# A change to a kernel

A Trainium2 kernel in Tile. Each change is traced through the code before it is run; then its result is given, and at the end why.

## The inputs

From the reference program:

~~~python
D_MODEL = 1024
BATCH = 1
SEQ = 512
DEPTH = 2
N_MIXERS = 4
EPS = 1e-6
D_FF = 2816
REL_BUCKETS = 32
REL_MAX_DIST = 2048
REL_HEADS = 8
A_HEADS = 8
A_HEAD_DIM = D_MODEL // A_HEADS
IDX_HEADS = 8
IDX_DIM = 64
TOPK_MAX = 256
Q_BLOCK = 128
A_SPLITS = (D_MODEL, 2 * D_MODEL, 3 * D_MODEL,
            3 * D_MODEL + IDX_HEADS * IDX_DIM,
            3 * D_MODEL + IDX_HEADS * IDX_DIM + IDX_DIM)
A_IN = 3 * D_MODEL + IDX_HEADS * IDX_DIM + IDX_DIM + IDX_HEADS
B_CHUNK = 128
B_HALF = 3 * D_MODEL
B_GROUPS = 8
C_KERNEL = 31
D_PAIRS = ((128, 1), (512, 4), (2048, 16))
D_NGROUPS = len(D_PAIRS)
D_HEADS = 8
D_HEAD_DIM = 64
D_BLOCK = 128
D_SPAN = D_BLOCK * max(dil for _, dil in D_PAIRS)
D_IN = 3 * D_NGROUPS * D_HEADS * D_HEAD_DIM
D_OUT = D_HEADS * D_HEAD_DIM
kernel_name = "hybrid_interleaved_dsa_gmlp_conv_dilated"
_drawn_inputs = setup_inputs
def setup_inputs(seed: int = 0) -> dict:
    key = jax.random.key(seed)
    ks = jax.random.split(key, 32)
    nrm = lambda k, shape, s: jax.random.normal(k, shape, jnp.float32) * s
    nA, nB, nC, nD = n_uses(0), n_uses(1), n_uses(2), n_uses(3)
    D = D_MODEL
    return {
        "x": nrm(ks[0], (BATCH, SEQ, D), 1.0),
        "norm_g": 1.0 + nrm(ks[1], (DEPTH, 3, D), 0.05),
        "final_g": 1.0 + nrm(ks[2], (D,), 0.05),
        "ffn_w_in": nrm(ks[3], (DEPTH, 2, D, 2 * D_FF), D ** -0.5),
        "ffn_w_out": nrm(ks[4], (DEPTH, 2, D_FF, D), D_FF ** -0.5),
        "rel_table": nrm(ks[5], (REL_BUCKETS, REL_HEADS), 0.5),
        "a_w_in": nrm(ks[6], (nA, D, A_IN), D ** -0.5),
        "a_w_out": nrm(ks[7], (nA, D, D), D ** -0.5),
        "b_w_in": nrm(ks[8], (nB, D, 2 * B_HALF), D ** -0.5),
        "b_b_in": nrm(ks[9], (nB, 2 * B_HALF), 0.02),
        "b_ln_g": 1.0 + nrm(ks[10], (nB, B_HALF), 0.05),
        "b_ln_b": nrm(ks[11], (nB, B_HALF), 0.02),
        "b_w_sp": nrm(ks[12], (nB, B_GROUPS, B_CHUNK, B_CHUNK), B_CHUNK ** -0.5),
        "b_b_sp": 1.0 + nrm(ks[13], (nB, B_GROUPS, B_CHUNK), 0.05),
        "b_w_out": nrm(ks[14], (nB, B_HALF, D), B_HALF ** -0.5),
        "c_w_pw1": nrm(ks[15], (nC, D, 2 * D), D ** -0.5),
        "c_b_pw1": nrm(ks[16], (nC, 2 * D), 0.02),
        "c_w_dw": nrm(ks[17], (nC, C_KERNEL, D), C_KERNEL ** -0.5),
        "c_b_dw": nrm(ks[18], (nC, D), 0.02),
        "c_ln_g": 1.0 + nrm(ks[19], (nC, D), 0.05),
        "c_ln_b": nrm(ks[20], (nC, D), 0.02),
        "c_w_pw2": nrm(ks[21], (nC, D, D), D ** -0.5),
        "c_b_pw2": nrm(ks[22], (nC, D), 0.02),
        "d_w_in": nrm(ks[23], (nD, D, D_IN), D ** -0.5),
        "d_w_out": nrm(ks[24], (nD, D_OUT, D), D_OUT ** -0.5),
    }
def setup_inputs(seed=0):
    import zlib
    import numpy as np
    out = dict(_drawn_inputs(seed))
    spreads = {}
    factors = {'b_b_in': 3.843, 'b_ln_g': 3.371, 'b_ln_b': 8.0, 'b_b_sp': 3.186}
    for name, (base, spread) in spreads.items():
        noise = np.random.default_rng([zlib.crc32(name.encode()), seed]).standard_normal(out[name].shape)
        drawn = base * np.exp(spread * noise) if base else spread * noise
        out[name] = __import__('jax').numpy.asarray(drawn.astype(out[name].dtype))
    for name, factor in factors.items():
        out[name] = (out[name] * factor).astype(out[name].dtype)
    return out
~~~

## The kernel

This version passes the check below. Parts that the changes do not touch are left out, as marked.

~~~python
import itertools
import math
from contextlib import ExitStack
import numpy as np
import concourse.bass as bass
import concourse.tile as tile
from concourse import mybir
from concourse.masks import make_identity
from concourse._compat import with_exitstack
F32 = mybir.dt.float32
F32R = mybir.dt.float32r
I32 = mybir.dt.int32
AF = mybir.ActivationFunctionType
ALU = mybir.AluOpType
PSUM = bass.MemoryType.PSUM
P = 128
D = 1024
S = 512
KD = D // P
NT = S // P
DFF = 2816
EPS = 1e-6
HEADS = 8
IDX_HEADS = 8
IDX_DIM = 64
TOPK = 128
BUCKETS = 32
MAX_DIST = 2048
BH = 3072
NBH = BH // P
GROUPS = 8
GT = NBH // GROUPS
MAGIC = float(0x5F3759DF)
NOT_CAUSAL = -3.0e38
TAKEN = -3.3e38
MASKED = -3.0e38
LOAD = 8
HALF = S // 2
PLAIN = 4
CHUNKS = (2, 4, 3)
FFN_PLAN = "P" * 8 + "SS" + "P" * 8 + "SSSS" + "P" * 8 + "SSS" + "P" * 6
PLAN = FFN_PLAN + "P" * 37 + FFN_PLAN + FFN_PLAN + "P" * 72 + FFN_PLAN
LAST = 2 * CHUNKS[-1]
WARM = 24
N_LOADS = sum(4 if k == "S" else 1 for k in PLAN)
N_PIECES = N_LOADS * LOAD
TBW = 640
class WeightStream:
    RINGS = {"raw": 4, "r22": 2, "w": 3, "x": 2}
    FORMS = 7
# ... lines 51 to 64 left out
        self.raw, self.conv = {}, {}
# ... lines 66 to 68 left out
        self.current, self.at_unit, self.at = -1, -1, LOAD
# ... lines 70 to 74 left out
    def _free(self, ring, below):
        used, n = self.used[ring], self.RINGS[ring]
        return len(used) < n or used[-n] < below
    def _load_to(self, n, between=None):
        while self.loaded < min(n, N_LOADS):
# ... lines 80 to 83 left out
            if ring == "r22":
                t = self.spool.tile([P, LOAD * P], F32, tag="r22", bufs=2, name=f"raw{i}")
            else:
                t = self.pool.tile([P, LOAD * P], F32, tag="raw", bufs=4, name=f"raw{i}")
            self.used[ring].append(last)
            if between is None:
                self.nc.sync.dma_start(t, self.dram[i])
            else:
                half = LOAD // 2 * P
                self.nc.sync.dma_start(t[:, :half], self.dram[i, :, :half])
                between()
                self.nc.sync.dma_start(t[:, half:], self.dram[i, :, half:])
            self.raw[i] = t
            self.loaded += 1
    def _parts(self, u, ring):
        if ring is None:
            self.conv[u] = self.extra
            return self.extra
        pool = self.pool if ring == "w" else self.spool
        hi = pool.tile([P, LOAD * P], F32R, tag=ring + "hi", bufs=self.RINGS[ring], name=f"whi{u}")
        lo = pool.tile([P, LOAD * P], F32R, tag=ring + "lo", bufs=self.RINGS[ring], name=f"wlo{u}")
        self.used[ring].append(u)
        self.conv[u] = (hi, lo)
        return hi, lo
    def _split(self, src, hi, lo, s=slice(0, LOAD * P)):
        self.nc.scalar.activation(hi[:, s], src[:, s], AF.Copy)
        self.lo_engine.tensor_tensor(lo[:, s], src[:, s], hi[:, s].bitcast(F32), op=ALU.subtract)
    def start(self, between):
        self._load_to(1, between)
    def first_half(self):
        hi, lo = self._parts(0, "w")
        self._split(self.raw[0], hi, lo, slice(0, LOAD // 2 * P))
        self.converted = 1
    def _prepare(self, u):
# ... lines 118 to 131 left out
        if f in (1, 2):
            t = self.spool.tile([P, LOAD * P], F32, tag="wsum", bufs=2, name=f"wsum{u}")
# ... lines 134 to 169 left out
    def _next(self):
        if self.current < self.at_unit + 1:
            self.current = self.at_unit + 1
        u = self.at_unit = self.current
        if u and self.units[u][0] == "P":
            self._convert_to(u + 1 + min(4, u + 1))
        if self.converted <= u:
            self._convert_to(u + 1)
        assert self.converted > u
        return u
    def ahead(self):
        self.current = self.at_unit + 1
        self._convert_to(self.current + 5)
# ... lines 183 to 195 left out
    def form(self, f, specs):
        assert self.at == LOAD
        u = self._next()
        assert self.units[u][0] == "F" and self.units[u][2] == f
        if f == 0:
            self.specs += specs
        return self.conv[u]
    def background_until(self, done):
        while not done():
            self.background.pop(0)()
@with_exitstack
def tile_trunk(ctx: ExitStack, tc, specs_out, xT, wst, gT, gl, rel, onehot, bu, bv, lng, lnb, wspT, bsp, out):
    nc = tc.nc
    const = ctx.enter_context(tc.tile_pool(name="const", bufs=1))
    wpool = ctx.enter_context(tc.tile_pool(name="wpool", bufs=1))
    small = ctx.enter_context(tc.tile_pool(name="small", bufs=1))
    psum = ctx.enter_context(tc.tile_pool(name="psum", bufs=1, space=PSUM))
    dram = ctx.enter_context(tc.tile_pool(name="dram", bufs=1, space=bass.MemoryType.DRAM))
    ctx.enter_context(tc.manual_schedule())
    counter = [0]
    def uname(s):
        counter[0] += 1
        return f"{s}_{counter[0]}"
    def pad(pool, size):
        pool.tile([P, size // 4], F32, name=uname("pad"))
    W = WeightStream(nc, wpool, wst)
    mm = nc.tensor.matmul
    def bank(tag="acc"):
        return psum.tile([P, 512], F32, tag=tag, bufs=4, name=uname(tag))
    H = [const.tile([P, S], F32, name=f"h{j}") for j in range(KD)]
    pad(const, 480)
    XH = [const.tile([P, S], F32R, name=f"xh{j}") for j in range(KD)]
    XL = [const.tile([P, S], F32R, name=f"xl{j}") for j in range(KD)]
    pad(const, 32)
    pad(small, 64)
    g_sb = const.tile([P, 7, KD], F32, name="g_sb")
    nc.scalar.dma_start(g_sb, gT)
    W.start(lambda: nc.sync.dma_start(H[0], xT[0]))
    for j in range(1, KD):
        if j in (2, 4, 6):
            W._load_to(j // 2 + 1)
        nc.sync.dma_start(H[j], xT[j])
    ident = const.tile([P, P], F32, name="ident")
    make_identity(nc, ident)
    ones = const.tile([P, P], F32, name="ones")
    nc.vector.memset(ones, 1.0)
    ones_r = const.tile([P, P], F32R, name="ones_r")
# ... lines 243 to 246 left out
    def rsqrt(v, shape):
        i = small.tile(shape, I32, tag=f"s0_{shape[1]}", bufs=1, name=uname("nwi"))
        t = small.tile(shape, F32, tag=f"s1_{shape[1]}", bufs=1, name=uname("nwt"))
        y = small.tile(shape, F32, tag=f"nwy{shape[1]}", bufs=1, name=uname("nwy"))
        nc.vector.tensor_scalar(i, v.bitcast(I32), 1, None, op0=ALU.logical_shift_right)
        nc.vector.tensor_scalar(y.bitcast(I32), i, -1.0, MAGIC, op0=ALU.mult, op1=ALU.add)
        for _ in range(3):
            nc.vector.tensor_tensor(t, y, y, op=ALU.mult)
            nc.vector.scalar_tensor_tensor(t, t, -0.5, v, op0=ALU.mult, op1=ALU.mult)
            nc.vector.scalar_tensor_tensor(y, t, 1.5, y, op0=ALU.add, op1=ALU.mult)
        return y
    acc = [None]
    def weigh(j, norm):
        g = g_sb[:, norm, j:j + 1]
        nc.scalar.activation(XH[j], H[j], AF.Copy, scale=g)
        nc.vector.scalar_tensor_tensor(XL[j], H[j], g, XH[j].bitcast(F32), op0=ALU.mult, op1=ALU.subtract)
    def square(j, s=slice(0, S), adder=nc.vector):
        if j == 0:
            if s.start == 0:
                acc[0] = small.tile([P, S], F32, tag="acc", bufs=1, name=uname("sqacc"))
            nc.scalar.activation(acc[0][:, s], H[j][:, s], AF.Square)
        else:
            sq = small.tile([P, S], F32, tag="s0_512", bufs=1, name=uname("sq"))
            nc.scalar.activation(sq[:, s], H[j][:, s], AF.Square)
            adder.tensor_tensor(acc[0][:, s], acc[0][:, s], sq[:, s], op=ALU.add)
    behind_it = []
    def prepare(j, norm):
        g = g_sb[:, norm, j:j + 1]
        nc.scalar.activation(XH[j], H[j], AF.Copy, scale=g)
        if j == 0:
            acc[0] = small.tile([P, S], F32, tag="acc", bufs=1, name=uname("sqacc"))
            nc.scalar.activation(acc[0], H[j], AF.Square)
        else:
            sq = small.tile([P, S], F32, tag=f"s{j % 2}_512", bufs=1, name=uname("sq"))
            nc.scalar.activation(sq, H[j], AF.Square)
        def rest():
            nc.vector.scalar_tensor_tensor(XL[j], H[j], g, XH[j].bitcast(F32), op0=ALU.mult, op1=ALU.subtract)
            if j:
                nc.vector.tensor_tensor(acc[0], acc[0], sq, op=ALU.add)
        behind_it.append(rest)
        while len(behind_it) > (j < KD - 1):
            behind_it.pop(0)()
    def mul3(ps, w, x, first, last, **kw):
        (wh, wl), (xh, xl) = w, x
        mm(ps, wh, xh, start=first, stop=False, **kw)
        mm(ps, wh, xl, start=False, stop=False, **kw)
        mm(ps, wl, xh, start=False, stop=last, **kw)
    def x_parts(k):
        return XH[k], XL[k]
    def group(banks, cols, K, spec, parts=x_parts, hooks={}, stop=True):
        for k in range(K):
            for ps, c in zip(banks, cols):
                mul3(ps, W.take(spec(k, c)), parts(k), k == 0, stop and k == K - 1)
            if k in hooks:
                hooks[k]()
        if K in hooks:
            hooks[K]()
    def single(ps, c, K, spec, parts=x_parts):
        for k in range(K):
            mul3(ps, W.take(spec(k, c)), parts(k), k == 0, k == K - 1)
    def split(src, hi, lo):
        nc.scalar.activation(hi, src, AF.Copy)
        nc.vector.tensor_tensor(lo, src, hi.bitcast(F32), op=ALU.subtract)
    def parts_of_squares():
        ah = small.tile([P, S], F32R, tag="s0_512", bufs=1, name=uname("ah"))
        al = small.tile([P, S], F32R, tag="s1_512", bufs=1, name=uname("al"))
        split(acc[0], ah, al)
        return ah, al
    def scale_columns(ps, parts):
        for t in range(NT):
            for part in parts:
                mm(ps[:, 2 * t:2 * t + 2], part[:, t * P:(t + 1) * P], ones_r[:, :2], start=part is parts[0],
                   stop=part is parts[1])
        v = small.tile([P, NT], F32, tag="vcol", bufs=1, name=uname("vcol"))
        nc.vector.tensor_scalar(v, ps[:, :2 * NT].rearrange("p (t e) -> p t e", e=2)[:, :, 0], 1.0 / D, EPS,
                                op0=ALU.mult, op1=ALU.add)
        return rsqrt(v, [P, NT])
    def scale_rows(rc, ps, halves=True):
        for t in range(NT):
            mm(ps[:, t * P:(t + 1) * P], rc[:, t:t + 1].broadcast_to([P, P]), ident, start=True, stop=True)
        rb = small.tile([P, S], F32, tag="nwy512", bufs=1, name=uname("rb"))
        rh = small.tile([P, S], F32, tag="ms", bufs=1, name=uname("rh")) if halves else None
        nc.scalar.activation(rb, ps, AF.Copy)
        if halves:
            nc.scalar.activation(rh, ps, AF.Copy, scale=0.5)
        return rb, rh
    def norm_hooks(R, ps, k):
        def parts():
            R["sq"] = parts_of_squares()
        def columns():
            R["c"] = scale_columns(ps, R["sq"])
        def rows():
            R["b"], _ = scale_rows(R["c"], ps, False)
        return {k: parts, k + 1: columns, k + 2: rows}
    def ffn(layer, which, norm, finish, begin=None, hooks=None, aside=None, last=None, tags=("acc", "aux")):
        NJ = DFF // P
        KP = KD // 2
        tag_of = lambda i: tags[i % 2]
        n1, n2 = slice(0, HALF), slice(HALF, S)
        with tc.tile_pool(name=uname("ffn"), bufs=1) as fp:
            W.spool = fp
            pad(fp, 352 if begin else 448)
            TH = [fp.tile([P, 4, HALF], F32R, name=uname("th")) for _ in range(KP)]
            TL = [fp.tile([P, 4, HALF], F32R, name=uname("tl")) for _ in range(KP)]
            def gate_tile():
                return fp.tile([P, 2, S], F32, tag="gate", bufs=2, name=uname("gate"))
            def y_tiles():
                return (fp.tile([P, 2, S], F32R, tag="yh", bufs=4, name=uname("yh")),
                        fp.tile([P, 2, S], F32R, tag="yl", bufs=4, name=uname("yl")))
            spare = y_tiles()
            pad(fp, 256)
            if begin:
                begin(spare)
            def temp(name, width=S):
                return fp.tile([P, width], F32, tag=name, bufs=1, name=uname(name))
            def sums(kp):
                xg, t = [temp("m1"), temp("m5")], [temp("u2"), temp("u3")]
                for i in range(2):
                    k = 2 * kp + i
                    nc.scalar.activation(xg[i], H[k], AF.Copy, scale=g_sb[:, norm, k:k + 1])
                tt = nc.vector.tensor_tensor
                tt(t[0][:, n1], xg[0][:, n2], xg[0][:, n1], op=ALU.subtract)
                tt(t[0][:, n2], xg[1][:, n2], xg[0][:, n2], op=ALU.subtract)
                tt(t[1][:, n1], xg[1][:, n2], t[0][:, n1], op=ALU.subtract)
                tt(t[1][:, n2], xg[1][:, n1], t[1][:, n1], op=ALU.subtract)
                for i in range(2):
                    split(t[i], *(x[kp][:, 2 * i:2 * i + 2].rearrange("p a b -> p (a b)") for x in (TH, TL)))
            def right(f, kp):
                if f in (0, 3, 5):
                    k, s = ((2 * kp, n1), (2 * kp + 1, n1), (2 * kp + 1, n2))[(0, 3, 5).index(f)]
                    return XH[k][:, s], XL[k][:, s]
                i = {1: 0, 4: 1, 2: 2, 6: 3}[f]
                return TH[kp][:, i], TL[kp][:, i]
            def spec_in(k, c):
                return ("ffn_w_in", (layer, which), k * P, [(0, c * P, P)])
            def spec_pairs(pair):
                return [spec_in(2 * kp + odd, col + pair + p)
                        for odd, col in ((0, 0), (0, NJ), (1, NJ), (1, 0)) for p in range(2) for kp in range(KP)]
            R, Y, later = {}, [], []
            def as_y(g):
                yh, yl = y_tiles()
                flat = "p a b -> p (a b)"
                nc.scalar.activation(yh.rearrange(flat), g.rearrange(flat), AF.Copy)
                later.append(lambda: nc.vector.tensor_tensor(yl.rearrange(flat), g.rearrange(flat),
                                                             yh.rearrange(flat).bitcast(F32), op=ALU.subtract))
                Y.append((yh, yl))
            def step():
                for _ in range(min(1, len(later))):
                    later.pop(0)()
            def flush():
                while later:
                    later.pop(0)()
            def plain_pairs(banks, g):
                for i in range(2):
                    nc.vector.tensor_tensor(g[:, i], banks[2 * i], R["b"], op=ALU.mult)
                nc.scalar.activation(g, g, AF.Silu)
                def up():
                    for i in range(2):
                        nc.vector.tensor_tensor(g[:, i], g[:, i], banks[2 * i + 1], op=ALU.mult)
                later.append(up)
                later.append(lambda: as_y(g))
            def two_pairs(pair, tag, between=()):
                A, B, C = bank(tag), bank(tag), bank(tag)
                g = gate_tile()
                specs = spec_pairs(pair)
                copies = {}
                def product(f, ps, first, last, name=None):
                    wh, wl = W.form(f, specs)
                    for p in range(2):
                        for kp in range(KP):
                            s = slice((p * KP + kp) * P, (p * KP + kp + 1) * P)
                            mul3(ps[:, p * HALF:(p + 1) * HALF], (wh[:, s], wl[:, s]), right(f, kp),
                                 first and kp == 0 and p == 0, last and kp == KP - 1, skip_group_check=True)
                    if name:
                        copy(name, ps)
                    W.ahead()
                def copy(name, ps):
                    copies[name] = temp(name)
                    nc.scalar.activation(copies[name], ps, AF.Copy)
                def halves(x):
                    return x.rearrange("p (q n) -> p q n", n=HALF)
                between = list(between)
                def tick():
                    if between:
                        between.pop(0)()
                    step()
                product(0, A, True, True, "m1")
                tick()
                product(1, C, True, True, "m5")
                tick()
                product(2, A, False, True, "u2")
                tick()
                product(3, B, True, True)
                nc.vector.tensor_tensor(g[:, :, n1], halves(B), halves(copies["m1"]), op=ALU.add)
                tick()
                product(4, A, False, True, "u3")
                nc.vector.tensor_tensor(copies["u3"], copies["u3"], copies["m5"], op=ALU.add)
                tick()
                product(5, C, False, True)
                nc.vector.tensor_tensor(g[:, :, n2], halves(C), halves(copies["u2"]), op=ALU.add)
                nc.vector.tensor_tensor(g, g, R["b"].unsqueeze(1).broadcast_to([P, 2, S]), op=ALU.mult)
                tick()
                product(6, A, False, True)
                flush()
                def up():
                    nc.vector.tensor_tensor(g[:, :, n1], g[:, :, n1], halves(A), op=ALU.mult)
                    nc.vector.tensor_tensor(g[:, :, n2], g[:, :, n2], halves(copies["u3"]), op=ALU.mult)
                later.append(lambda: nc.scalar.activation(g, g, AF.Silu))
                later.append(up)
                later.append(lambda: as_y(g))
            def scale():
                R["ps"] = R.get("ps") or bank(tags[1])
                R["c"] = scale_columns(R["ps"], R["sq"])
            def spread():
                R["b"], R["h"] = scale_rows(R["c"], R["ps"])
            def hook(k):
                if hooks:
                    hooks[k]()
                elif k == 5:
                    scale()
                elif k == 7:
                    spread()
                elif k == 3:
                    R["sq"] = parts_of_squares()
                if k > 3 + (not hooks):
                    sums(k - 4 - (not hooks))
            banks = [bank(tags[0]) for _ in range(4)]
            group(banks, [0, NJ, 1, NJ + 1], KD, spec_in, hooks={k: lambda k=k: hook(k) for k in range(KD)})
            g = [gate_tile() for _ in range(2)]
            R["ps"] = R.get("ps") or bank(tags[1])
            rest = [bank(tags[1]) for _ in range(2)]
            if not hooks:
                plain_pairs(banks, g[0])
            single(rest[0], 2, KD, spec_in)
            if hooks:
                R["sq"] = parts_of_squares()
                scale()
            else:
                sums(3)
            step()
            single(rest[1], NJ + 2, KD, spec_in)
            if hooks:
                spread()
                plain_pairs(banks, g[0])
            step()
            rest.append(bank(tags[1]))
            single(rest[2], 3, KD, spec_in)
            step()
            rest.append(bank(tags[1]))
            single(rest[3], NJ + 3, KD, spec_in)
            flush()
            done, n_dp = 0, 0
            for ci, dps in enumerate(CHUNKS):
                p0 = done
                if ci:
                    Y.clear()
                done += 2 * dps
                if ci == 0:
                    done += PLAIN
                for i in range(dps):
                    pair = PLAIN + 2 * n_dp
                    between = ()
                    if n_dp == 0:
                        between = [lambda: plain_pairs(rest, g[1])]
                    if aside:
                        aside(n_dp)
                    if last and n_dp == sum(CHUNKS) - 1:
                        between = last[0](bank("acc"), gate_tile)
                    two_pairs(pair, tag_of(n_dp), between)
                    n_dp += 1
                flush()
                n_k = done - p0
                tag0 = tag_of(n_dp)
                tag1 = tag_of(n_dp + 1)
                def spec_out(k, c, p0=p0):
                    return ("ffn_w_out", (layer, which), (p0 + k) * P, [(0, c * P, P)])
                def y_parts(k, s=slice(0, S)):
                    return Y[k // 2][0][:, k % 2, s], Y[k // 2][1][:, k % 2, s]
                end = ci == len(CHUNKS) - 1
                if end and last:
                    W.extra = [x[0].rearrange("p a b -> p (a b)") for x in (TH, TL)]
                    last[1](n_k, spec_out, y_parts, R["c"], temp)
                    continue
                if end:
                    W.spool = None
                def add(j, ps):
                    t = gate_tile()[:, 0]
                    nc.vector.tensor_tensor(t, ps, R["h"], op=ALU.mult)
                    nc.vector.tensor_tensor(H[j], H[j], t, op=ALU.add)
                    if end:
                        finish(j)
                first = [bank(tag0) for _ in range(4)]
                group(first, range(4), n_k, spec_out, y_parts)
                for j in range(4):
                    add(j, first[j])
                for j in range(4, KD):
                    ps = bank(tag1)
                    single(ps, j, n_k, spec_out, y_parts)
                    add(j, ps)
    def load_table(oh_sb):
        rel_sb = bp.tile([BUCKETS, HEADS], F32, name="rel_sb")
        nc.gpsimd.dma_start(rel_sb, rel)
        nc.gpsimd.dma_start(oh_sb, onehot)
        return rel_sb, oh_sb
    def bias_rows(rel_sb, oh_sb, oh):
        rows = bp.tile([HEADS, TBW], F32, name="rows")
        rh = bp.tile([BUCKETS, HEADS], F32R, name="rh")
        rl = bp.tile([BUCKETS, HEADS], F32R, name="rl")
        nc.scalar.activation(oh, oh_sb, AF.Copy)
        split(rel_sb, rh, rl)
        for s in (slice(0, TBW // 2), slice(TBW // 2, TBW)):
            ps = bank("aux")
            mm(ps[:HEADS, :TBW // 2], rh, oh[:, s], start=True, stop=False)
            mm(ps[:HEADS, :TBW // 2], rl, oh[:, s], start=False, stop=True)
            nc.vector.tensor_copy(rows[:, s], ps[:HEADS, :TBW // 2])
        d = dram.tile([HEADS, TBW], F32, name="dist_rows")
        nc.gpsimd.dma_start(d, rows)
        return d, dram.tile([HEADS, P, TBW], F32, name="dist")
    def spread_bias(rows, d, h):
        nc.scalar.dma_start(d[h], bass.AP(tensor=rows.tensor, offset=rows.offset + h * TBW, ap=[[0, P], [1, TBW]]))
    def mixer_a(dist, next_norm):
        QI0 = 3 * D
        KI0 = QI0 + IDX_HEADS * IDX_DIM
        WI0 = KI0 + IDX_DIM
        def spec_a(k, c):
            if c == "kw":
                return ("a_w_in", (0,), k * P, [(0, KI0, IDX_DIM), (IDX_DIM, WI0, IDX_HEADS)])
            return ("a_w_in", (0,), k * P, [(0, c, P)])
        with ExitStack() as stack:
            ap = stack.enter_context(tc.tile_pool(name="mixa", bufs=1))
            V = [ap.tile([P, D], F32, name=f"v{t}") for t in range(NT)]
            score = {b: ap.tile([P, (b + 1) * P], F32, name=f"score{b}") for b in range(1, NT)}
            pad(ap, 288)
            rq = ap.tile([P, NT], F32, name="rq")
            caus = ap.tile([P, P], F32, name="caus")
            nc.gpsimd.memset(caus, 0.0)
            nc.gpsimd.affine_select(out=caus, in_=caus, compare_op=ALU.is_ge, fill=MASKED, base=0,
                                    pattern=[[-1, P]], channel_multiplier=1)
            mask = {0: caus}
            R = {}
            kw, ps = bank(), bank()
            pq = [bank("aux") for _ in range(4)]
            group([kw] + pq, ["kw"] + [QI0 + P * i for i in range(4)], KD, spec_a, hooks=norm_hooks(R, ps, 4))
            rb = R["b"]
            QK = {}
            def projections(heads, tag):
                for h in heads:
                    for which in range(2):
                        ps = bank(tag)
                        for k in range(KD):
                            mul3(ps, W.take(spec_a(k, which * D + h * P)), x_parts(k), k == 0, k == KD - 1)
                            yield
                        t = ap.tile([P, S], F32, tag="qk", bufs=12, name=uname("qk"))
# ... lines 600 to 604 left out
            def max8(b, m):
                m[0] = ap.tile([P, 8], F32, tag="m8", bufs=4, name=uname("m8"))
                nc.vector.max(m[0], score[b])
            def replace8(b, m):
                nc.vector.match_replace(out=score[b], in_to_replace=m[0], in_values=score[b], imm_value=TAKEN)
            def to_mask(b):
                nc.vector.tensor_scalar(score[b], score[b], (TAKEN + NOT_CAUSAL) / 2, MASKED,
                                        op0=ALU.is_gt, op1=ALU.mult)
                mask[b] = score[b]
            def top_k(b):
                m = [None]
                return [lambda: max8(b, m), lambda: replace8(b, m)] * (TOPK // 8) + [lambda: to_mask(b)]
            def interleave(a, b):
                pairs = [f for ab in zip(a, b) for f in ab]
                n = min(len(a), len(b))
                return pairs + a[n:] + b[n:]
            with tc.tile_pool(name="mixai", bufs=1) as ip:
                ki = ip.tile([P, S], F32, name="ki")
                kh = ip.tile([P, S], F32R, name="kh")
                kl = ip.tile([P, S], F32R, name="kl")
                wiT = ip.tile([IDX_DIM + IDX_HEADS, S], F32, name="wiT")
                wi = ip.tile([P, NT, IDX_HEADS], F32, name="wi")
# ... lines 627 to 634 left out
                for h in range(IDX_HEADS):
                    a, b = (lo, hi) if h % 2 == 0 else (hi, lo)
                    t = ip.tile([P, S], F32R, name=f"qs{h}")
# ... lines 638 to 655 left out
                def score_one(b, h):
# ... lines 657 to 662 left out
                    rl = ip.tile([P, S], F32, tag="rl", bufs=3, name=uname("rl"))
# ... lines 664 to 674 left out
                def v_half(c, tag):
                    banks = [bank(tag) for _ in range(NT)]
                    for k in range(KD):
                        wh, wl = W.take(*[spec_a(k, 2 * D + c * 512 + i * P) for i in range(4)])
                        for t in range(NT):
                            xh, xl = XH[k][:, t * P:(t + 1) * P], XL[k][:, t * P:(t + 1) * P]
                            mm(banks[t], xh, wh, start=k == 0, stop=False)
                            mm(banks[t], xl, wh, start=False, stop=False)
                            mm(banks[t], xh, wl, start=False, stop=k == KD - 1)
                        for _ in range(min(3, len(todo))):
                            score_one(*todo.pop(0))
                    for t in range(NT):
                        nc.scalar.activation(V[t][:, c * 512:(c + 1) * 512], banks[t], AF.Copy,
                                             scale=R["c"][:, t:t + 1])
                W.pops = 2
# ... lines 690 to 693 left out
            vp = stack.enter_context(tc.tile_pool(name="mixav", bufs=1))
            pad(vp, 352)
            O = {}
            first = []
            def spec_o(k, c):
                return ("a_w_out", (0,), k * P, [(0, c * P, P)])
            def out_first():
                first.extend(bank() for _ in range(4))
                for k in range(HEADS - 1):
                    while k not in O:
                        yield
                    for j in range(3):
                        mul3(first[j], W.take(spec_o(k, j)), O[k], k == 0, False)
                        yield
            fill = itertools.chain(projections(range(4, HEADS), "acc"), out_first())
            def filler(n):
                for _ in range(n):
                    next(fill, None)
            prob, tb, turned = {}, {}, {}
            def load_bias(h):
                t = vp.tile([P, S], F32, tag="tb", bufs=3, name=uname("tb"))
                nc.gpsimd.dma_start(t, bass.AP(tensor=dist.tensor, offset=dist.offset + h * P * TBW + P - 1,
                                               ap=[[TBW - 1, P], [1, S]]))
                tb[h] = t
            def logits(h, b):
# ... lines 719 to 721 left out
                lg = vp.tile([P, S], F32, tag="lg", bufs=2, name=uname("lg"))
                pr = vp.tile([P, S], F32, tag="pr", bufs=5, name=uname("pr"))
                st = vp.tile([P, 4], F32, tag="st", bufs=5, name=uname("st"))
                nc.vector.scalar_tensor_tensor(lg[:, :n], ps[:, :n], rq[:, b:b + 1], tb[h][:, S - n:], op0=ALU.mult,
                                               op1=ALU.add)
                W.background_until(lambda: b in mask)
                nc.vector.tensor_tensor_reduce(out=lg[:, :n], in0=lg[:, :n], in1=mask[b], scale=1.0,
                                               scalar=-3.4e38, op0=ALU.add, op1=ALU.max, accum_out=st[:, 0:1])
# ... lines 730 to 732 left out
            def normalize(h, b):
                n = (b + 1) * P
                pr, st = prob[h, b]
                nc.vector.reciprocal(st[:, 3:4], st[:, 2:3])
                nc.vector.tensor_scalar(pr[:, :n], pr[:, :n], st[:, 3:4], None, op0=ALU.mult)
            def turn(h, b):
                n = (b + 1) * P
                pr, _ = prob.pop((h, b))
                ps = bank("aux")
                for j in range(b + 1):
                    nc.tensor.transpose(ps[:, j * P:(j + 1) * P], pr[:, j * P:(j + 1) * P], ident)
                pT = vp.tile([P, S], F32, tag="pT", bufs=2, name=uname("pT"))
                nc.scalar.activation(pT[:, :n], ps[:, :n], AF.Copy)
                turned[h, b] = pT
            po = [None]
            def values(h, b):
                if b == 0:
                    po[0] = first[3] if first else bank()
                pT = turned.pop((h, b))
                for j in range(b + 1):
                    mm(po[0][:, b * P:(b + 1) * P], V[j][:, h * P:(h + 1) * P], pT[:, j * P:(j + 1) * P],
                       start=j == 0, stop=j == b)
                if b == NT - 1:
                    oh = vp.tile([P, S], F32R, name=f"oh{h}")
                    ol = vp.tile([P, S], F32R, name=f"ol{h}")
                    split(po[0], oh, ol)
                    O[h] = (oh, ol)
# ... lines 760 to 781 left out
            def finish(j, ps):
                nc.vector.tensor_tensor(H[j], ps, H[j], op=ALU.add)
                prepare(j, next_norm)
# ... lines 785 to 788 left out
            last = HEADS - 1
            group(first[3:], [3], last, spec_o, lambda k: O[k], stop=False)
            for j in range(4):
                mul3(first[j], W.take(spec_o(last, j)), O[last], False, True)
                finish(j, first[j])
            for j in range(4, KD):
                ps = bank("aux")
                single(ps, j, HEADS, spec_o, lambda k: O[k])
                finish(j, ps)
    def mixer_b(next_norm):
        with tc.tile_pool(name="mixb", bufs=1) as bp:
            V = [bp.tile([P, BH], F32, name=f"bv{t}") for t in range(NT)]
            wT = bp.tile([P, GROUPS, P], F32, name="wT")
            wsum = bp.tile([P, GROUPS, P], F32, name="wsum")
            bs = bp.tile([P, GROUPS, P], F32, name="bs")
            bu_sb = bp.tile([P, NBH], F32, name="bu_sb")
            lng_sb = bp.tile([P, NBH], F32, name="lng_sb")
            lnb_sb = bp.tile([P, NBH], F32, name="lnb_sb")
            stats = bp.tile([P, NT, 6, 6], F32, name="stats")
            mv = bp.tile([P, NT, 2], F32, name="mv")
            ve = bp.tile([P, NT], F32, name="ve")
            pad(bp, 32)
            R = {}
            with tc.tile_pool(name="mixbv", bufs=1) as vp:
                bias = vp.tile([P, BH], F32, name="bias")
# ... lines 814 to 820 left out
                nc.gpsimd.affine_select(out=wT, in_=wT, compare_op=ALU.is_ge, fill=0.0, base=0,
                                        pattern=[[0, GROUPS], [1, P]], channel_multiplier=-1)
                hooks = norm_hooks(R, bank("aux"), 4)
                for c in range(6):
                    tag = "aux" if c % 2 else "acc"
                    banks = [bank(tag) for _ in range(NT)]
                    for k in range(KD):
                        wh, wl = W.take(*[("b_w_in", (0,), k * P, [(0, BH + c * 512 + i * P, P)]) for i in range(4)])
                        for t in range(NT):
                            xh, xl = XH[k][:, t * P:(t + 1) * P], XL[k][:, t * P:(t + 1) * P]
                            mm(banks[t], xh, wh, start=k == 0, stop=False)
                            mm(banks[t], xl, wh, start=False, stop=False)
                            mm(banks[t], xh, wl, start=False, stop=k == KD - 1)
                        if c == 0 and k in hooks:
                            hooks[k]()
                        if c == 1 and k == 3:
                            for g2 in range(2):
# ... lines 838 to 842 left out
                    for t in range(NT):
                        z = vp.tile([P, 512], F32, tag="z", bufs=2, name=uname("z"))
                        sl = slice(c * 512, (c + 1) * 512)
                        nc.vector.scalar_tensor_tensor(z, banks[t], R["c"][:, t:t + 1], bias[:, sl],
                                                       op0=ALU.mult, op1=ALU.add)
                        nc.scalar.activation(V[t][:, sl], z, AF.Gelu_apprx_tanh)
# ... lines 849 to 855 left out
            def normalize(c, t):
                v = V[t][:, c * 512:(c + 1) * 512]
                nc.vector.tensor_scalar(v, v, mv[:, t, 0:1], rs[:, t:t + 1], op0=ALU.subtract, op1=ALU.mult)
                normed[0] += 1
            W.background += [lambda c=c, t=t: normalize(c, t) for c in range(6) for t in range(NT)]
            CH = 8
            with tc.tile_pool(name="mixbu", bufs=1) as up:
                Y = {}
                def u_part(d):
                    ps = bank("acc")
                    single(ps, d, KD, lambda k, c: ("b_w_in", (0,), k * P, [(0, c * P, P)]))
                    u = up.tile([P, S], F32, tag="u", bufs=3, name=uname("u"))
                    nc.vector.tensor_tensor(u, ps, rb, op=ALU.mult)
                    nc.scalar.activation(u, u, AF.Gelu_apprx_tanh, bias=bu_sb[:, d:d + 1])
                    return u
                def gated(d, u):
                    g = d // GT
                    W.background_until(lambda: normed[0] >= NT * (d // 4 + 1))
                    ps = bank("aux")
                    for t in range(NT):
                        mm(ps[:, t * P:(t + 1) * P], V[t][:, d * P:(d + 1) * P], wT[:, g, :], start=True, stop=True)
                    t1 = up.tile([P, P], F32, tag="t1", bufs=2, name=uname("t1"))
                    nc.vector.scalar_tensor_tensor(t1, wsum[:, g, :], lnb_sb[:, d:d + 1], bs[:, g, :],
                                                   op0=ALU.mult, op1=ALU.add)
                    y = up.tile([P, NT, P], F32, tag="y", bufs=1, name=uname("y"))
# ... lines 881 to 885 left out
                    yh = up.tile([P, S], F32R, tag="byh", bufs=CH + 1, name=uname("byh"))
                    yl = up.tile([P, S], F32R, tag="byl", bufs=CH + 1, name=uname("byl"))
                    split(yf, yh, yl)
                    Y[d] = (yh, yl)
                def out_part(ch):
                    d0 = ch * CH
                    last = d0 + CH == NBH
                    def spec(k, c):
                        return ("b_w_out", (0,), (d0 + k) * P, [(0, c * P, P)])
                    banks = {j: bank("acc") for j in range(4)} if last else {}
                    if last:
                        group(banks.values(), range(4), CH, spec, lambda k: Y[d0 + k])
                    for j in range(KD):
                        if j not in banks:
                            banks[j] = bank("aux" if last else "acc")
                            single(banks[j], j, CH, spec, lambda k: Y[d0 + k])
                        nc.vector.tensor_tensor(H[j], banks[j], H[j], op=ALU.add)
                        if last:
                            prepare(j, next_norm)
# ... lines 905 to 913 left out
    def into(norm):
        return lambda j: prepare(j, norm)
    def behind(k):
        if k + 1 < KD:
            weigh(k + 1, 0)
        square(k)
        if k == 3:
            dist.extend(bias_rows(*table))
    W.first_half()
    weigh(0, 0)
    with tc.tile_pool(name="bias", bufs=1) as bp:
        table, dist = [], []
        def begin(spare):
            oh, oh_sb = (t.rearrange("p a b -> p (a b)")[:BUCKETS, :TBW] for t in spare)
            table.extend(load_table(oh_sb.bitcast(F32)))
            table.append(oh)
        ffn(0, 0, 0, into(1), begin, {k: lambda k=k: behind(k) for k in range(KD)},
            aside=lambda i: 0 < i <= HEADS and spread_bias(*dist, i - 1))
    mixer_a(dist[1], 2)
    ffn(0, 1, 2, into(3))
    ffn(1, 0, 3, into(4), tags=("aux", "acc"))
    mixer_b(5)
    turned, final = [None], {}
    def turn_back(t, half):
        ps = turned[0]
        for i in range(4):
            nc.tensor.transpose(ps[:, i * P:(i + 1) * P], H[4 * half + i][:, t * P:(t + 1) * P], ident)
        if not half:
            final[t] = W.spool.tile([P, D], F32, tag=("r22", "wsum")[t // 2], bufs=2, name=uname("turned"))
        nc.scalar.activation(final[t][:, half * 512:(half + 1) * 512], ps, AF.Copy)
    gains = []
    def last_block(ps, tile):
        turned[0] = ps
        def load_gains():
            t = tile()
            nc.gpsimd.dma_start(t, bass.AP(tensor=gl.tensor, offset=gl.offset, ap=[[0, P], [1, D]]))
            gains.extend(t[:, half] for half in range(2))
            turn_back(1, 0)
        turn = [lambda a=a: turn_back(*a) for a in ((0, 0), (0, 1), (1, 1))]
        return turn[:2] + [lambda: None] * 2 + [load_gains, turn[2]]
    def last_product(n_k, spec, y_parts, rc, temp):
        rh = temp("last_rh", NT)
        nc.vector.tensor_scalar(rh, rc, 0.5, None, op0=ALU.mult)
        sums = temp("last_sums", 2 * NT)
        weights = {}
        def product(t, half, ps, k):
            if k not in weights:
                weights[k] = W.take(*[spec(k, c) for c in range(KD)])
            s = slice(half * 512, (half + 1) * 512)
            wh, wl = (w[:, s] for w in weights[k])
            yh, yl = y_parts(k, slice(t * P, (t + 1) * P))
            mm(ps, yh, wh, start=k == 0, stop=False)
            mm(ps, yl, wh, start=False, stop=False)
            mm(ps, yh, wl, start=False, stop=k == n_k - 1)
        weighed = {}
        def rest(t, half, ps):
            x = final[t][:, half * 512:(half + 1) * 512]
            nc.vector.scalar_tensor_tensor(x, ps, rh[:, t:t + 1], x, op0=ALU.mult, op1=ALU.add)
            junk = small.tile([P, S], F32, tag="s0_512", bufs=1, name=uname("junk"))
            i = 2 * t + half
            nc.scalar.activation(junk, x, AF.Square, accum_out=sums[:, i:i + 1])
            y = weighed[t, half] = temp(("m1", "m5", "u2", "u3")[i % 4])
            nc.vector.tensor_tensor(y, x, gains[half], op=ALU.mult)
        def store(t):
            v = small.tile([P, 1], F32, tag="v", bufs=1, name=uname("v"))
            nc.vector.tensor_tensor(v, sums[:, 2 * t:2 * t + 1], sums[:, 2 * t + 1:2 * t + 2], op=ALU.add)
            nc.vector.tensor_scalar(v, v, 1.0 / D, EPS, op0=ALU.mult, op1=ALU.add)
            rs = rsqrt(v, [P, 1])
            for half, queue in ((0, nc.scalar), (1, nc.sync)):
                y = weighed[t, half]
                if half:
                    nc.vector.tensor_scalar(y, y, rs[:, :1], None, op0=ALU.mult)
                else:
                    nc.scalar.activation(y, y, AF.Copy, scale=rs[:, :1])
                queue.dma_start(out[t, :, half * 512:(half + 1) * 512], y)
        group2 = [(t, half, bank("aux")) for t in range(2) for half in range(2)]
        for k in range(n_k):
            for t, half, ps in group2:
                product(t, half, ps, k)
            if k < 4:
                turn_back(2 + k // 2, k % 2)
        for t, half, ps in group2:
            rest(t, half, ps)
            if half:
                store(t)
        for t in range(2, NT):
            for half in range(2):
                ps = bank("acc")
                for k in range(n_k):
                    product(t, half, ps, k)
                rest(t, half, ps)
            store(t)
    ffn(1, 1, 5, None, last=(last_block, last_product))
    assert len(W.specs) == N_PIECES
    specs_out += W.specs
def _buckets():
    m = np.arange(TBW)
    d = np.maximum(S - 1 - m, 0)
    half = BUCKETS // 2
    df = np.maximum(d, 1).astype(np.float32)
    large = half + (np.log(df / np.float32(half)) / np.float32(math.log(MAX_DIST / half))
                    * np.float32(BUCKETS - half)).astype(np.int32)
    b = np.where(d < half, d, np.minimum(large, BUCKETS - 1))
    return (np.arange(BUCKETS)[:, None] == b[None, :]).astype(np.float32)
def kernel(**inputs):
    import concourse.bacc as bacc
    from concourse.bass_utils import run_bass_kernel_spmd
    a = {k: np.asarray(v) for k, v in inputs.items()}
    c = np.ascontiguousarray
    gains = np.concatenate([a["norm_g"].reshape(6, D), a["final_g"].reshape(1, D)], axis=0)
    arrays = {
        "xT": c(a["x"][0].T.reshape(KD, P, S)),
        "wst": np.zeros((N_LOADS, P, LOAD * P), np.float32),
        "gT": c(gains.reshape(7, KD, P).transpose(2, 0, 1)),
        "gl": c(a["final_g"].reshape(D)),
        "rel": c(a["rel_table"]),
        "onehot": _buckets(),
        "bu": c(a["b_b_in"][0, :BH].reshape(NBH, P).T),
        "bv": c(a["b_b_in"][0, BH:]),
        "lng": c(a["b_ln_g"][0].reshape(NBH, P).T),
        "lnb": c(a["b_ln_b"][0].reshape(NBH, P).T),
        "wspT": c(a["b_w_sp"][0].transpose(2, 0, 1)),
        "bsp": c(a["b_b_sp"][0].reshape(GROUPS * P)),
    }
    nc = bacc.Bacc("TRN2", target_bir_lowering=False, num_devices=1, dynamic_dma_scratch_size=8192)
    aps = [nc.dram_tensor(f"in_{n}", v.shape, mybir.dt.from_np(v.dtype), kind="ExternalInput").ap()
           for n, v in arrays.items()]
    out = nc.dram_tensor("out_0", (NT, P, D), F32, kind="ExternalOutput").ap()
    specs = []
    with tile.TileContext(nc) as tc:
        tile_trunk(tc, specs, *aps, out)
    wst = arrays["wst"].reshape(N_LOADS, P, LOAD, P)
    for i, (name, lead, r0, cols) in enumerate(specs):
        w = a[name][lead]
        for to, frm, n in cols:
            wst[i // LOAD, :, i % LOAD, to:to + n] = w[r0:r0 + P, frm:frm + n]
    r = run_bass_kernel_spmd(nc, [{f"in_{n}": v for n, v in arrays.items()}], core_ids=[0])
    got = r.results[0]["out_0"]
    return c(got.reshape(1, S, D))
~~~

## The check

Each version is built for the chip and then run in the instruction-level simulator with its race detector on. The run must end, and the outputs must be finite and agree with the reference within bounds. A version can fail by a data race, a semaphore race, a deadlock, NaN or inf, wrong values, a read of memory that it has not written, or a refusal by the build. The simulator fills memory that was never written with NaN and refuses most reads of bytes that still belong to an earlier tile. Tile gives a tile its slot at its first write; tiles of one tag take their slots in the order in which the code first writes them, while other ready work may be reordered; a deadlock over slots is found when the kernel is built.

## Change 1, to the kernel above

~~~diff
--- before.py
+++ after.py
@@ -396,9 +396,10 @@
             def flush():
                 while later:
                     later.pop(0)()
-            def plain_pairs(banks, g):
+            def plain_gates(banks, g):
                 for i in range(2):
                     nc.vector.tensor_tensor(g[:, i], banks[2 * i], R["b"], op=ALU.mult)
+            def plain_pairs(banks, g):
                 nc.scalar.activation(g, g, AF.Silu)
                 def up():
                     for i in range(2):
@@ -476,25 +477,29 @@
             R["ps"] = R.get("ps") or bank(tags[1])
             rest = [bank(tags[1]) for _ in range(2)]
             if not hooks:
-                plain_pairs(banks, g[0])
+                plain_gates(banks, g[0])
             single(rest[0], 2, KD, spec_in)
             if hooks:
                 R["sq"] = parts_of_squares()
                 scale()
             else:
+                plain_pairs(banks, g[0])
                 sums(3)
-            step()
             single(rest[1], NJ + 2, KD, spec_in)
             if hooks:
                 spread()
-                plain_pairs(banks, g[0])
+                plain_gates(banks, g[0])
             step()
             rest.append(bank(tags[1]))
             single(rest[2], 3, KD, spec_in)
             step()
+            if hooks:
+                plain_pairs(banks, g[0])
+            plain_gates(rest, g[1])
             rest.append(bank(tags[1]))
             single(rest[3], NJ + 3, KD, spec_in)
-            flush()
+            step()
+            plain_pairs(rest, g[1])
             done, n_dp = 0, 0
             for ci, dps in enumerate(CHUNKS):
                 p0 = done
@@ -506,8 +511,6 @@
                 for i in range(dps):
                     pair = PLAIN + 2 * n_dp
                     between = ()
-                    if n_dp == 0:
-                        between = [lambda: plain_pairs(rest, g[1])]
                     if aside:
                         aside(n_dp)
                     if last and n_dp == sum(CHUNKS) - 1:
@@ -1002,7 +1005,9 @@
                 for k in range(n_k):
                     product(t, half, ps, k)
                 rest(t, half, ps)
-            store(t)
+                if (t, half) == (NT - 1, 0):
+                    store(t - 1)
+        store(NT - 1)
     ffn(1, 1, 5, None, last=(last_block, last_product))
     assert len(W.specs) == N_PIECES
     specs_out += W.specs
~~~

### Trace

1. The diff, hunk by hunk.
 - Hunk 1: `plain_pairs` is cut in two. `plain_gates` writes `g[:, i]` from `banks[2 * i]` and `R["b"]`. `plain_pairs` keeps the Silu and appends `up` and `as_y` to `later`.
 - Hunk 2: the calls around `rest[0]` to `rest[3]` move. One `step()` goes. The closing `flush()` becomes a single `step()` followed by `plain_pairs(rest, g[1])`. It touches tag `gate` (bufs=2), tags `yh`/`yl` (bufs=4), and the banks of tags[0] and tags[1] (bufs=4 each).
 - Hunk 3: `between = [lambda: plain_pairs(rest, g[1])]` for `n_dp == 0` goes.
 - Hunk 4: in `last_product`, `store(2)` moves behind `rest(3, 0)`, and `store(NT - 1)` comes after the loop. It touches temps m1, m5, u2, u3 and the small tiles of `rsqrt`.

2. Does `plain_gates(rest, g[1])` index a missing bank? At the call `rest` holds three banks. The loop reads `banks[0]` and `banks[2]`, that is rest[0] and rest[2], and both `single` calls are already issued. `up` reads `banks[1]` and `banks[3]` only when popped. By then `rest.append(bank(tags[1]))` has run on the same list, and rest[3] is written. The indices hold.

3. Is `R["b"]` written before every gate? With hooks, `spread()` stands just above `plain_gates(banks, g[0])`. Without hooks, `hook(7)` calls `spread()` inside the first group. The multiply by `R["b"]` precedes Silu in both forms, and for g[1] the Silu follows its gates. The gates run on VectorE with one PSUM input and one SBUF input, which is legal. Values are unchanged.

4. PSUM slots, first `ffn` (hooks given, tags acc/aux). `banks` fills acc slots 0 to 3. R["ps"], rest[0], rest[1] and rest[2] fill aux slots 0 to 3. rest[3] takes the slot of R["ps"], whose last reads are the two activations of `scale_rows` in `spread()`, issued earlier. The first `two_pairs` takes A, B, C in acc slots 0, 1, 2. Those need the reads of banks[0], banks[1] and banks[2]. Gates for g[0] read 0 and 2. `up0` reads 1 and 3 and is popped by the `step()` after rest[3], before A is written. The second `two_pairs` uses aux, and needs `up1` issued, which happens within the first one. No stall over banks.

5. The queue `later` without hooks, traced by hand. After rest[0]: `plain_pairs(banks, g[0])` gives [up0, asy0]. The step after rest[1] pops up0, leaving [asy0]. The step after rest[2] runs asy0, leaving [yl0], where yl0 is the subtract `yl = g - yh`. The step after rest[3] runs yl0, leaving []. Then `plain_pairs(rest, g[1])` leaves [up1, asy1]. All reads of g[0] are issued before `two_pairs`. This branch drains exactly as the old `flush()` did for g[0].

6. The same queue with hooks, the case of `ffn(0, 0, ...)`, which passes `{k: lambda ...}`. The step after rest[1] finds []. The step after rest[2] finds []. Only then does `plain_pairs(banks, g[0])` run, giving [up0, asy0]. The step after rest[3] pops up0, leaving [asy0]. `plain_pairs(rest, g[1])` gives [asy0, up1, asy1]. No flush follows, so g[0] still has unissued readers on entry to `two_pairs`.

7. Question: are those readers issued before the third `gate` tile is written? `gate_tile()` has `bufs=2`, g[0] and g[1] hold both slots, and `g = gate_tile()` in `two_pairs` needs the slot of g[0]. `between` is now empty, so each `tick()` pops one entry:
 - after product 0: asy0 runs (the yh0 activation) and appends yl0, leaving [up1, asy1, yl0];
 - after product 1: up1, leaving [asy1, yl0];
 - after product 2: asy1, which appends yl1, leaving [yl0, yl1];
 - after product 3: before the next `tick()`, `nc.vector.tensor_tensor(g[:, :, n1], halves(B), halves(copies["m1"]), op=ALU.add)` is the first write of the third gate tile.
 yl0, which reads `g.rearrange(flat)` of g[0], is popped only at the tick behind that write. Both are VectorE instructions. The write needs the slot of g[0], the slot is freed only after yl0, and yl0 stands behind the write in VectorE's order. The Trainium skill states that VectorE's queue is strict FIFO, so yl0 cannot overtake the write.

8. Can a scheduler move yl0 ahead at build time? The kernel enters `tc.manual_schedule()`, and the hand-paced `step`/`tick` calls rest on the written order. Under that order no ready VectorE work can step past the blocked write. Were ready work reordered, yl0 would be free once yh0 exists and the stall would vanish. This is the one uncertainty. In the old code `flush()` issued up0, asy0 and yl0 before the loop, and g[1]'s work took ticks 0 to 2, so the third gate tile found its slot free.

9. Steady state afterwards: `two_pairs` ends with `flush()` and then three entries (Silu, up, asy). At the next product 3 the gate tile taken belongs to two pairs back, fully drained. Only the first trip with hooks goes wrong.

10. `yh`/`yl` slots: `spare` takes one of each in the first ffn. Its readers in `bias_rows` are issued at k=3. Y then has four pairs in chunk 0 (two plain, two Strassen-like), and the fourth reuses the slot of `spare`. No cycle.

11. The tail of `last_product`. `rest` picks temps by i % 4: t=2 takes m1, m5 and t=3 takes u2, u3. `rest(3, 0)` writes u2, last read by `store(1)`, already issued. `store(2)` then reads m1 and m5, which nobody rewrites, and columns 4 and 5 of `sums`. `store(3)` follows `rest(3, 1)`. At t=2 the condition `(t, half) == (NT - 1, 0)` is false, so each of tiles 2 and 3 is stored once. The order of `v` and `rsqrt` tiles is serial on single slots. Nothing fails here.

12. Weighing: the cycle of step 7 is met in the very first ffn, on the first pair of chunk 0, and does not depend on data. VectorE's write to the third gate tile waits for yl0, which is queued behind it. The other moves close. The forecast is a slot deadlock found when the kernel is built, with the reordering question of step 8 as the remaining doubt.

Verdict before the run: it deadlocks (chance of passing: 7 in 100).

### Result

The version deadlocked.

~~~text
DeadlockException: Deadlock detected!
Tile raw17_849 (needed by I-850, InstDMACopy from kernel.py::90) is waiting for a slot of tag 'raw' of pool 'wpool' (bufs=4); all of that tag's slots are held by raw12_495, raw13_643, raw15_647, raw16_653.
Tile gate_66_611 (needed by I-755, InstTensorTensor from kernel.py::441) is waiting for a slot of tag 'gate' of pool 'ffn_5' (bufs=2); all of that tag's slots are held by gate_48_428, gate_49_429.
If the tiles on a line above must be live at the same time, raise bufs= for their tag or give some of them another tag.
  line 1048, in kernel: with tile.TileContext(nc) as tc:
~~~

## Trying a fix

Step 7 found this. The message's I-755 is the `halves(B)` add, first write of gate_66_611; gate_48_428 is `g[0]`, its `yl` subtract queued behind that add, and gate_49_429 is `g[1]`. The raw17_849 line likely follows from the blocked VectorE queue.

~~~diff
--- before.py
+++ after.py
@@ -493,7 +493,7 @@
             rest.append(bank(tags[1]))
             single(rest[2], 3, KD, spec_in)
-            step()
             if hooks:
                 plain_pairs(banks, g[0])
+            step()
             plain_gates(rest, g[1])
             rest.append(bank(tags[1]))
~~~

With hooks, the step behind rest[2] now pops up0 and the one behind rest[3] runs asy0, leaving [yl0, up1, asy1]. Tick 0 issues yl0, before the third gate tile's write behind product 3. Only yl1, a reader of g[1], may stay later. Without hooks the order is unchanged. The banks and yh/yl slots keep their order. The remaining risk is a fault in the tail or in the left-out weight stream that the deadlock hid. Chance of passing: 90 in 100.

The patched version passed the check.

The run confirms that the build now completes and the outputs agree with the reference; the patched version was not run on a chip. The patch cures the fault and keeps every hunk of the change. It gives up one overlap: `up` of `g[0]`, which waits for the Silu, now stands on VectorE ahead of `plain_gates(rest, g[1])`. The moved stores passed with the rest and were not tested alone.

## Why change 1 failed

The deciding rule is that a tag with two slots gives a third tile none until an old tile's last reader is ordered. It comes from the `bufs=2` of `gate_tile()` and from the message. In the original kernel with hooks, the `step()` calls after `rest[1]` and `rest[2]` issued g[0]'s `up` and `as_y`, and `flush()` issued the `yl` subtract, so g[0] was drained before the loop.

On a chip. The build stops while the instructions are being ordered, so no program exists and nothing reaches a chip.

The trace in hindsight. Step 7 decided it, on the queue traced in step 6. One sentence of step 8 is false: in the old code `flush()` did not issue up0, asy0 and yl0. With hooks, single steps had already popped up0 and asy0, and `flush()` issued only yl0. Without hooks, three single steps had popped all of them, so step 5's comparison with the old `flush()` is false in the same way: that `flush()` found nothing of g[0] left. In both branches g[0] was drained before the loop, so the forecast is not affected. Step 9's "two pairs back" does not hold for the first two pairs of a later chunk: `add` takes eight `gate` tiles between chunks. Their readers are issued at once, so its conclusion stands. Step 8 took `tc.manual_schedule()` to keep the written order, which was partly a guess. The result settles that doubt, since no reordering rescued the subtract. Step 7 leaned on the engine's FIFO, while the stop came from ordering at build time. The trace did not mention the `raw` tag. It named no second fault, and the patched version, which passed with the bank and store moves in place, supports its closing of them.

To carry over. When a `flush()` of a deferred-work queue is replaced by single steps, replay the queue for each branch, counting entries that append further entries. Where all slots of a tag are held, check that the last reader of one old tile is popped before the first write of the tile that needs its slot.
